# Two-layer hybrid step with modulated norm, convolution branch and recurrent heads

A Trainium2 kernel in Tile, and a series of changes to it. Each change is traced through the code, then its result is given.

The kernel runs two layers over 384 tokens and 2048 channels as one unrolled program under `tc.manual_schedule()`, so each engine receives its instructions in the order of the code. Weight halves arrive by DMA in `w32` tiles, ACT copies their high part, DVE or Pool subtracts the low part, and `mm3` multiplies them with three matmuls into PSUM. A modelled `clock` per engine and the `booked` records decide while the program is built when the generators in `tasks` and the weight conversions are issued. `slot` weaves these around each block of matmuls, and `settle` advances the model until a condition holds. Tile's semaphores order writers and readers, while tags such as `t2` (36 slots) and `pg` (4 PSUM banks) rotate, so the reads that free a slot have to be able to run before the write that takes it.

## The inputs

The reference program's inputs, by name, type and shape:

~~~text
x_prompt: float32 [1, 128, 2048]
x_sample: float32 [1, 256, 2048]
state_delta: float32 [1, 2, 2, 8, 128, 128]
c: float32 [1, 2048]
c_ctx: float32 [2048]
w_mod: float32 [2, 2048, 6144]
b_mod: float32 [2, 6144]
norm_g: float32 [2, 2048]
w_in: float32 [2, 2048, 11296]
conv_a_w: float32 [2, 31, 1024]
conv_a_b: float32 [2, 1024]
ln_a_g: float32 [2, 1024]
ln_a_b: float32 [2, 1024]
w_pa: float32 [2, 1024, 2048]
conv_qkv_w: float32 [2, 3, 3072]
a_log: float32 [2, 2, 8]
dt_bias: float32 [2, 2, 8]
head_norm_g: float32 [2, 128]
w_pb: float32 [2, 1024, 2048]
w_o: float32 [2, 2048, 2048]
final_norm_g: float32 [2048]
~~~

## The kernel

This version passes the check below. Parts that the changes do not touch are left out, as marked.

~~~python
from contextlib import ExitStack
import concourse.bass as bass
import concourse.tile as tile
from concourse import mybir
from concourse._compat import with_exitstack
F32 = mybir.dt.float32
F32R = mybir.dt.float32r
I32 = mybir.dt.int32
AF = mybir.ActivationFunctionType
ALU = mybir.AluOpType
P = 128
D = 2048
KT = D // P
NTOK = 384
NB = 3
CTX = slice(0, 128)
LAT = slice(128, 384)
DEPTH = 2
H = 8
NI = 6
CW = 31
GW = 64
EPS = 1e-6
NEG = -1.0e30
POOL = 4
OPEN = 18
WT = 5
NA = 3
DX = 7
DY = 5
DZ = 12
TP = 33
PD = 4
CX = 4
HNA = 2
MG = 0.3
WL = 1.5
SAME = 0.125
CROSS = 0.2
SLACK = 0.2
RAW_J = (6, 12)
EARLY_J = (1, 2, 4, 6, 8, 10, 11, 12, 14)
START = ("", "eFEE", "FEEE", "FEEE", "FEEE", "FEE", "FEE", "FEE", "F")
FILL = 0.0
PAR = [("norm_g", 16), ("b_mod", 48), ("conv_w", 8 * CW), ("conv_b", 8), ("ln_g", 8),
       ("ln_b", 8), ("cqkv", 24 * 3), ("hn_g", 1), ("a_log", 16), ("dt_bias", 16)]
PAR_OFF = {}
_o = 0
for _n, _w in PAR:
    PAR_OFF[_n] = (_o, _o + _w)
    _o += _w
NPAR = _o
CST = [("ident", 128), ("mask_f", 128), ("mask_b", 128), ("xmask", 64), ("hmask", 32), ("lowneg", 1), ("hsel", 2),
       ("ones", 128), ("sel32", 32), ("sel2", 2)]
CST_OFF = {}
_o = 0
for _n, _w in CST:
    CST_OFF[_n] = (_o, _o + _w)
    _o += _w
NCST = _o
@with_exitstack
def hybrid_step_kernel(ctx: ExitStack, tc: tile.TileContext, x_in, cvec, w_mod, w_modt, w_first, w_in, w_ba,
                       w_p, w_o, params, fin_g, state, consts, tris, y_out, st_out):
    nc = tc.nc
    ctx.enter_context(tc.manual_schedule())
    clock = {"pe": 0.0, "dve": 0.0, "act": 0.0, "pool": 0.0, "sp": 0.0, "dma": 0.0}
    pull = [lambda t: False]
    port = {"dve": [], "pool": []}
    booked = {}
    last = [0.0]
    def size(ap):
        n = 1
        for v in ap.shape[1:]:
            n *= v
        return n
    def region(ap):
        dims = list(ap.ap)
        pst, pn = dims[0]
        off = ap.offset
        f = sum(abs(st) * (n - 1) for st, n in dims[1:]) + 1
        if pst == 0 or ap.tensor.name.startswith(("in_", "out_", "dd", "dx", "gdram", "gpart", "x_spill")):
            return 0, 128, 0, 1 << 30
        return off // pst, off // pst + pn, off % pst, off % pst + f
    def ready(e, outs, ins):
        t = 0.0
        for aps, wr in ((ins, False), (outs, True)):
            for ap in aps:
                a, b, c, d = region(ap)
                for r in booked.get(ap.tensor.name, ()):
                    if r[0] < b and a < r[1] and r[2] < d and c < r[3]:
                        for fin, eng in ((r[4], r[5]), (r[6], r[7]))[:2 if wr else 1]:
                            if eng == e:
                                fin += SAME if e in ("dve", "act", "pool") else -1.0
                            else:
                                fin += CROSS
                            t = max(t, fin)
        return t
    def port_free(e, t):
        for a, b in port["pool" if e == "dve" else "dve"]:
            if a <= t < b:
                return b
        return t
    def on_port(e, ins):
        return e == "pool" or not any(x.tensor.name.startswith(("pm", "pg", "px")) for x in ins)
    def book(e, cost, outs, ins, latency=0.0):
# ... lines 106 to 126 left out
        return fin
    def aps(*a):
        return [x for x in a if isinstance(x, bass.AP)]
    def act(out, in_, func, **k):
        rows_ = aps(k.get("scale"), k.get("bias"))
        c = (0.05 if in_.tensor.name.startswith("p") else 0.093) + 0.093 * len(rows_) + size(in_) * 0.834e-3
        book("act", c, [out] + aps(k.get("accum_out")), [in_] + rows_)
        return nc.scalar.activation(out, in_, func, **k)
    array = [(128, True, True)]
    def mm_(out, lhsT, rhs, start, stop):
        n = size(rhs)
        rows_, cols = lhsT.shape[0], size(lhsT)
        if rhs.dtype == F32R:
            c = (n + 32) / 2400.0
        elif rows_ == 128 and cols == 128:
            c = max(n, 120) / 600.0 + 0.01
        elif rows_ == 128:
            c = n / 2400.0 + 0.01
        else:
            c = 0.03 if rows_ == 32 else 0.05
        shape = (rows_, cols > 32, cols > 64)
        if shape != array[0]:
            c += 0.1
            array[0] = shape
        book("pe", c, [out], [lhsT, rhs])
        return nc.tensor.matmul(out, lhsT, rhs, start=start, stop=stop)
    def transpose(out, in_):
        book("pe", 0.11, [out], [in_])
        nc.tensor.transpose(out, in_, ident)
    filler = []
    filling = [False]
    def one_fill():
        while filler:
            filling[0] = True
            try:
                return next(filler[0]) != "wait"
            except StopIteration:
                filler.pop(0)
            finally:
                filling[0] = False
        return False
    def vec(f, rate=1.04e-3, e="dve", base=0.069):
        def g(**k):
            row = aps(k.get("scalar"), k.get("scalar1"))
            ins = aps(k.get("in0"), k.get("in1"), k.get("in_")) + row
            outs = [k["out"]] + aps(k.get("accum_out"))
            def start():
                t = max(ready(e, outs, ins), clock[e])
                return port_free(e, t) if on_port(e, ins) else t
# ... lines 176 to 192 left out
    def dma(out, in_, q="sp", after=0.0):
        eng = {"sp": nc.sync, "act": nc.scalar, "pool": nc.gpsimd}[q]
        t = clock[q] = max(clock[q], ready(q, [out], [in_]), after)
        n = 1
        for v in out.shape:
            n *= v
        fin = t + n * 4 / 250e3
        if n >= 16384 and in_.tensor.name.startswith("in_"):
            fin = clock["dma"] = max(clock["dma"], t) + n * 4 / 365e3
        book(q, 1.0 if q == "pool" else 0.35, [out], [in_], fin - t + 2.0)
        eng.dma_start(out=out, in_=in_)
    cpool = ctx.enter_context(tc.tile_pool(name="cpool", bufs=1))
    lpool = ctx.enter_context(tc.tile_pool(name="lpool", bufs=1))
    wpool = ctx.enter_context(tc.tile_pool(name="wpool", bufs=3))
    big = ctx.enter_context(tc.tile_pool(name="big", bufs=36))
    tmp = ctx.enter_context(tc.tile_pool(name="tmp", bufs=7))
    hpool = ctx.enter_context(tc.tile_pool(name="hpool", bufs=8))
    sub = ctx.enter_context(tc.tile_pool(name="sub", bufs=1))
    sml = ctx.enter_context(tc.tile_pool(name="sml", bufs=2))
    dram = ctx.enter_context(tc.tile_pool(name="dram", bufs=1, space=bass.MemoryType.DRAM))
    ps_m = ctx.enter_context(tc.tile_pool(name="ps_m", bufs=3, space=bass.MemoryType.PSUM))
    ps_g = ctx.enter_context(tc.tile_pool(name="ps_g", bufs=4, space=bass.MemoryType.PSUM))
    ps_x = ctx.enter_context(tc.tile_pool(name="ps_x", bufs=1, space=bass.MemoryType.PSUM))
    def t2(shape, dt=F32):
        return big.tile(list(shape), dt, tag="t2", name="t2")
    def t1(shape=(P, NTOK), dt=F32):
        return tmp.tile(list(shape), dt, tag="t1", name="t1")
    def h1(shape):
        return hpool.tile(list(shape), F32, tag="h1", name="h1")
    def sm(n, shape, bufs=2):
        return sml.tile(list(shape), F32, tag=n, name=n, bufs=bufs)
    def pm():
        return ps_m.tile([P, NTOK], F32, tag="pm", name="pm")
    banks = []
    def bank_free(n):
        rs = booked.get(n, ())
        return max(max(r[4], r[6]) for r in rs) if any(r[7] for r in rs) else 1e9
    def pg(shape):
        t = ps_g.tile(list(shape), F32, tag="pg", name="pg")
        n = t.tensor.name
        if len(banks) < 4:
            banks.append(n)
        else:
            i = min(range(4), key=lambda j: bank_free(banks[j]))
            f = bank_free(banks[i])
            if f < 1e9:
                booked[n] = [[0, 128, 0, 1 << 30, f, "free", f, ""]]
            banks[i] = n
        return t
    def enough(need):
        return 4 - len(banks) + sum(bank_free(n) + CROSS <= clock["pe"] for n in banks) >= need
    def px(shape):
        return ps_x.tile(list(shape), F32, tag="px", name="px")
    def blk(ap):
        return ap.rearrange("p (b i) -> p b i", b=NB)
    cst = cpool.tile([P, NCST], F32, name="cst")
    par = [cpool.tile([P, NPAR], F32, name=f"par{l}") for l in range(DEPTH)]
    fing = cpool.tile([P, KT], F32, name="fing")
    cv = cpool.tile([P, KT, 2], F32, name="cv")
    def C(n):
        a, b = CST_OFF[n]
        return cst[:, a:b]
    def PR(l, n):
        a, b = PAR_OFF[n]
        return par[l][:, a:b]
# ... lines 258 to 261 left out
    x_spill = dram.tile([KT, P, NTOK], F32, name="x_spill")
    parts = {}
    gpart = dram.tile([DEPTH * 88, P, NTOK], F32, name="gpart")
    gdram = [dram.tile([48, P], F32, name=f"gdram{l}") for l in range(DEPTH)]
    csil = cpool.tile([P, KT, 32], F32, name="csil")
    cth = cpool.tile([P, KT, 2], F32, name="cth")
# ... lines 268 to 271 left out
    modt = [cpool.tile([P, 48, 2], F32, name=f"modt{l}") for l in range(DEPTH)]
    amul = [cpool.tile([P, KT, 2], F32, name=f"amul{l}") for l in range(DEPTH)]
    ghalf = [cpool.tile([P, KT, 2], F32, name=f"ghalf{l}") for l in range(DEPTH)]
    cqh = [PR(l, "cqkv").rearrange("p (a b) -> p a b", b=3) for l in range(DEPTH)]
    cwh = [PR(l, "conv_w").rearrange("p (a b) -> p a b", b=CW) for l in range(DEPTH)]
    def halve(l):
        for n in ("cqkv", "conv_w", "ln_g", "ln_b"):
            ts(out=PR(l, n), in0=PR(l, n), scalar1=0.5, scalar2=None, op0=ALU.mult)
# ... lines 280 to 282 left out
    def need_dma(n):
        while dma_at[0] < min(n, len(halves)):
            h = halves[dma_at[0]]
            h["w"] = wpool.tile([P, 8, P], F32, tag="w32", name="w32", bufs=NW32)
            i = dma_at[0]
            for a, b, src in h["src"] if isinstance(h["src"], list) else ((0, 8, h["src"]),):
                dma(out=h["w"][:, a:b, :], in_=src, after=halves[i - NW32]["freed"] if i >= NW32 else 0.0)
            dma_at[0] += 1
    def convert(h):
        h["hi"] = wpool.tile([P, 8, P], F32R, tag="whi", name="whi", bufs=LA + 1)
        h["lo"] = wpool.tile([P, 8, P], F32R, tag="wlo", name="wlo", bufs=LA + 1)
        act(h["hi"], h["w"], AF.Copy)
    def low_part(h):
        f = ptt if h["pool"] else tt
        f(out=h["lo"], in0=h["w"], in1=h["hi"].bitcast(F32), op=ALU.subtract)
        h["free"] = True
        h["freed"] = clock["pool" if h["pool"] else "dve"] + CROSS
    lowering = [False]
    def next_low():
        h = halves[low_at[0]]
        low_at[0] += 1
        lowering[0] = True
        low_part(h)
        lowering[0] = False
    def one_low(t):
        if low_at[0] >= conv_at[0] or lowering[0] or halves[low_at[0]]["pool"]:
            return False
        h = halves[low_at[0]]
        if port_free("dve", max(clock["dve"], ready("dve", [h["lo"]], [h["w"], h["hi"]]))) >= t - SLACK:
            return False
        next_low()
        return True
    pull[0] = one_low
    def low_parts():
        while low_at[0] < conv_at[0]:
            next_low()
    def weights(cur):
        while conv_at[0] < min(cur + LA + 1, len(halves)):
            i = conv_at[0]
            if i >= NW32 and not halves[i - NW32].get("free"):
                break
            need_dma(i + 1)
            if i > cur and ready("act", [], [halves[i]["w"]]) > max(clock["act"], clock["pe"]) + CX:
                break
            convert(halves[i])
            conv_at[0] += 1
            if i <= cur:
                next_low()
        n = dma_at[0]
        while n < len(halves) and n < conv_at[0] + NW32 and (n < NW32 or halves[n - NW32].get("free")):
            n += 1
        need_dma(n)
    def mm3(acc, h, i, pair, first, last):
        hi, lo = h["hi"][:, i, :], h["lo"][:, i, :]
        mm_(acc, hi, pair[:, 0, :], start=first, stop=False)
        mm_(acc, hi, pair[:, 1, :], start=False, stop=False)
        mm_(acc, lo, pair[:, 0, :], start=False, stop=last)
    def split(pair, src, hi_act=True, lo_eng=None):
        if hi_act:
            act(pair[:, 0, :], src, AF.Copy)
        else:
            vcopy(out=pair[:, 0, :], in_=src)
        (lo_eng or tt)(out=pair[:, 1, :], in0=src, in1=pair[:, 0, :].bitcast(F32), op=ALU.subtract)
    tasks = []
    def spawn(gen, wait=0):
        t = [gen, wait, "v", 1]
        tasks.append(t)
        return t
    def phase(ph):
        for t in list(tasks):
            if t[2] != ph:
                continue
            if ph == "p" and (clock["pe"] < t[1] or not enough(t[3])):
                continue
            if ph == "v" and t[1] > 0:
                t[1] -= 1
                if t[1] > 0:
                    continue
            last[0] = 0.0
            try:
                r = next(t[0])
            except StopIteration:
                tasks.remove(t)
                continue
            matrix = isinstance(r, str)
            t[2] = "p" if matrix else "v"
            t[1] = max(last[0], clock["dve"], clock["act"]) + MG if matrix else (r or 1)
            t[3] = int(r[1:] or 1) if matrix else 1
    def settle(done):
        while not done():
            while one_fill():
                pass
            phase("v")
            clock["pe"] += 1.0
            for e in ("dve", "act"):
                clock[e] = max(clock[e], clock["pe"])
            phase("p")
    def fill():
        while clock["dve"] < clock["pe"] + FILL and one_fill():
            pass
    pending = []
    evicting = [iter(())]
    def finish_eviction():
        for _ in evicting[0]:
            pass
    def flush():
        finish_eviction()
        while pending:
            for _ in pending.pop(0)() or ():
                pass
    def slot(cur, mms):
        phase("v")
        finish_eviction()
        while len(pending) > PD:
            for _ in pending.pop(0)() or ():
                pass
        g = evicting[0] = (pending.pop(0)() if pending else None) or iter(())
        next(g, None)
        low_parts()
        if cur is not None:
            weights(cur)
        load_mods()
        next(g, None)
        mms()
        fill()
        phase("p")
    def mod_job(l, cs):
        w = []
        def load(n):
            for a in ((0, 3, 6), (9, 12, 15))[n]:
                b = min(a + 3, KT)
                t = t2([P, 3, 2, P])
                dma(out=t[:, 0:b - a], in_=w_mod[cs[0]][:, a:b])
                w.append(t)
        def run():
            v = pg([P, 2, P])
            for q in range(2):
                def mms(q=q):
                    for k in range(8 * q, 8 * q + 8):
                        g = 32 * (k % 4)
                        mm_(v[g:g + 32], csil[:, k, :], w[k // 3][:, k % 3], start=(k < 4), stop=(k >= 12))
                slot(last_half[0], mms)
            live[0] -= 6
            spawn(finish(v))
        def finish(v):
            vs = t1([P, 2, P])
            act(vs, v, AF.Copy)
            yield "p"
            o = pg([P, 2, 2])
            for i in range(2):
                mm_(o[:, i, :], vs[:, i, :], C("sel2"), start=True, stop=True)
            yield
            for i, c in enumerate(cs):
                tt(out=modt[l][:, c, :], in0=o[:, i, :],
                   in1=PR(l, "b_mod")[:, c:c + 1].to_broadcast([P, 2]), op=ALU.add)
                if 16 <= c < 32:
                    k = c - 16
                    stt(out=amul[l][:, k, :], in0=modt[l][:, c, :], scalar=1.0,
                        in1=PR(l, "norm_g")[:, k:k + 1].to_broadcast([P, 2]), op0=ALU.add, op1=ALU.mult)
            while "v" not in rs_x:
                yield
            make_hn(l, k)
            live[0] += 1 - (k % 2)
            yield "p"
            ba_mm(k)
            hn_done.add(k)
        return {"w": w, "load": [lambda n=n: load(n) for n in range(2)], "run": run}
    live = [KT // 2 + 1]
    last_half = [-1]
    loads, n_loads = [], [0]
    def load_mods(n=0):
        while n_loads[0] < len(loads) and (
                n_loads[0] < n or live[0] + 3 <= TP and clock["dma"] < clock["pe"] + (DX if n_loads[0] < DZ else DY)):
            loads[n_loads[0]]()
            n_loads[0] += 1
            live[0] += 3
    hn_done = set()
    mod_done = set()
    def mod_rows(groups):
# ... lines 462 to 464 left out
        def load(i):
            if i < len(todo):
                kh, l, c = todo[i]
                tiles[i] = sub.tile([P, 1024], F32, tag="ax", name="wm", bufs=NA)
                dma(out=tiles[i], in_=w_modt[16 * l + (c if l else c - 32), kh],
                    after=clock["dve"] + CROSS if i >= NA else 0.0)
        bc = {}
        def rows_of(kh):
# ... lines 473 to 484 left out
        part = lpool.tile([P, 48, 2, 4], F32, tag="part", name="part", bufs=1)
        junk = px([P, 512])
        for i, (kh, l, c) in enumerate(todo):
# ... lines 488 to 501 left out
            for gl, c0, n in groups:
                if kh == 1 and (l, c) == (gl, c0 + n - 1):
# ... lines 504 to 512 left out
                    mod_done.add((l, c0))
    def sumsq(dst, src, first, eng):
        if first:
            act(dst, src, AF.Square)
        else:
            s = t1()
            act(s, src, AF.Square)
            eng(out=dst, in0=dst, in1=s, op=ALU.add)
    def rsqrt(x, tag, n=NB):
        y, t = sm(tag, [P, NB])[:, 0:n], sm(tag + "t", [P, NB])[:, 0:n]
        k = 0.375
        ts(out=y.bitcast(I32), in0=x.bitcast(I32), scalar1=-0.5, scalar2=1597463007.0, op0=ALU.mult, op1=ALU.add)
        tt(out=t, in0=x, in1=y, op=ALU.mult)
        stt(out=t, in0=t, scalar=-0.5 * k, in1=y, op0=ALU.mult, op1=ALU.mult)
        stt(out=y, in0=t, scalar=1.5 * k, in1=y, op0=ALU.add, op1=ALU.mult)
        tt(out=t, in0=x, in1=y, op=ALU.mult)
        stt(out=t, in0=t, scalar=1.0 / (k * k), in1=y, op0=ALU.mult, op1=ALU.mult)
        stt(out=t, in0=t, scalar=-10.0 / 3, in1=t, op0=ALU.add, op1=ALU.mult)
        stt(out=y, in0=t, scalar=5.0, in1=y, op0=ALU.add, op1=ALU.mult)
        return y
    def rows(acc, n, out, more=None):
        s = pg([P, NB])
        for b in range(NB):
            mm_(s[:, b:b + 1], blk(acc)[:, b, :], ones[:, 0:1], start=True, stop=more is None)
            if more is not None:
                mm_(s[:, b:b + 1], blk(more)[:, b, :], ones[:, 0:1], start=False, stop=True)
        yield
        m = sm("rm", [P, NB])
        ts(out=m, in0=s, scalar1=1.0 / n, scalar2=EPS, op0=ALU.mult, op1=ALU.add)
        r = rsqrt(m, "rr")
        yield "p"
        o = pg([P, NB, P])
        for b in range(NB):
            transpose(o[:, b, :], r[:, b:b + 1].to_broadcast([P, P]))
        yield
        out.append(t1())
        act(out[0], o.rearrange("p b i -> p (b i)"), AF.Copy)
    def now(gen):
        for _ in gen:
            pass
    hn = [None] * KT
    xt = [None] * KT
    xpair = [None] * (KT // 2)
    acc_x = {}
    rs_x = {}
    def load_x0():
        for k2 in range(KT // 2):
            x = t2([P, 2, NTOK])
            dma(out=x, in_=x_in[2 * k2:2 * k2 + 2].rearrange("k p n -> p k n"))
            xt[2 * k2], xt[2 * k2 + 1] = x[:, 0, :], x[:, 1, :]
        acc = tmp.tile([P, NTOK], F32, tag="acc", name="accx", bufs=1)
        for k in range(KT):
            sumsq(acc, xt[k], k == 0, tt)
        acc_x["v"] = acc
    ba = {}
    raw, open_next = {}, []
    def make_raws():
        while (1, 0) not in mod_done:
            yield
        for k in range(8):
            while xt[k] is None:
                yield
            h = t1([P, NTOK + 2])
            for s, sl in ((0, CTX), (1, LAT)):
                act(h[:, sl], xt[k][:, sl], AF.Copy, scale=amul[1][:, k, s:s + 1])
            vcopy(out=h[:, NTOK:], in_=modt[1][:, k, :])
            raw[k] = t2([P, 2, NTOK + 2], F32R)
            split(raw[k], h, False, ptt)
            yield
    def load_ba(l):
        ba["w"] = t2([P, KT, 32])
        dma(out=ba["w"], in_=w_ba[l])
    def make_hn(l, k, lo_eng=ptt):
        if k == 0:
            if l:
                load_ba(l)
            ba["ps"] = px([P, NTOK])
        u, h = t1(), t1()
        for s, sl in ((0, CTX), (1, LAT)):
            stt(out=u[:, sl], in0=xt[k][:, sl], scalar=amul[l][:, k, s:s + 1], in1=rs_x["v"][:, sl],
                op0=ALU.mult, op1=ALU.mult)
            act(h[:, sl], u[:, sl], AF.Identity, bias=modt[l][:, k, s:s + 1])
        hn[k] = t2([P, 2, NTOK], F32R)
        split(hn[k], h, False, lo_eng)
    def ba_mm(k):
        if k % 4 < 3:
            return
        for half in range(2):
            for i in range(k - 3, k + 1):
                g = 32 * (i % 4)
                mm_(ba["ps"][g:g + 32, :], ba["w"][:, i, :], hn[i][:, half, :].bitcast(F32),
                    start=(i < 4 and half == 0), stop=(i >= 12 and half == 1))
    gd = {}
    def gates_small(l):
        bas = t1()
        act(bas, ba["ps"], AF.Copy)
        tri = t2([P, 6, P])
        dma(out=tri, in_=tris)
        yield "p"
        tok = pg([P, NB, 32])
        for b in range(NB):
            mm_(tok[:, b, :], blk(bas)[:, b, :], C("sel32"), start=True, stop=True)
        yield
        def hdb(t):
            return t.rearrange("p (h d b) -> p b d h", h=H, d=2)
        def L(n):
            return lpool.tile([P, 48], F32, tag=n, name=n, bufs=1)
# ... lines 620 to 647 left out
        ea = lpool.tile([P, 16], F32, tag="ea", name="ea", bufs=1)
# ... lines 649 to 662 left out
        def dhb(t):
            return t.rearrange("p (h d b) -> p d h b", h=H, d=2)
# ... lines 665 to 676 left out
        gts = lpool.tile([48, P], F32, tag="gts", name="gts", bufs=1)
# ... lines 678 to 681 left out
        gd["layer"] = l
    def conv3(l, ps, ci, out):
        c = cqh[l]
        y = t1()
# ... lines 686 to 696 left out
    def head_stats(l, hd):
# ... lines 698 to 735 left out
        hd["dec"] = dec
    def head_prep(hd, vs):
        while "dec" not in hd:
            yield
# ... lines 740 to 756 left out
    def invert(l, hd):
        NF = 3
# ... lines 759 to 769 left out
        dd = dram.tile([NI, P, 16], F32, tag="dd", name="dd", bufs=2)
        dma(out=dd.rearrange("n p j -> p n j"), in_=dc)
        yield 2
        NS = 8 * NI
        ax = sub.tile([NS, 16, 16], F32, tag="ax", name="ax", bufs=NA)
        dma(out=ax, in_=dd.rearrange("n (g i) j -> (n g) i j", g=8))
        pset(out=ax.rearrange("p i j -> p (i j)")[:, 0:256:17], value=1.0)
        for j in range(15):
            n, m = 15 - j, j + 1
            o = sub.tile([NS, 64], F32, tag="o", name="o", bufs=1)
# ... lines 780 to 783 left out
        dx = dram.tile([NS, 16, 16], F32, tag="dx", name="dx", bufs=2)
# ... lines 785 to 791 left out
        U = [h1([P, NF, P]) for _ in range(2)]
# ... lines 793 to 807 left out
        def diag(q):
            return slice(32 * q, 32 * q + 32)
# ... lines 810 to 836 left out
        def A(d, n):
            return ap[d][:, n, 0, :]
        def part(p):
            return slice(64 * p, 64 * p + 32), slice(64 * p + 32, 64 * p + 64), slice(64 * p, 64 * p + 64)
# ... lines 841 to 885 left out
    def col(n, h, d, b):
        c = 6 * h + 3 * d + b
        return gd[n][:, c:c + 1]
# ... lines 889 to 900 left out
        def vnew(rhs, blocks):
            p = pg([P, 2, P])
            for d, b in blocks:
                mm_(p[:, d, :], U[d][:, b, :], rhs[d], start=True, stop=True)
            return p
# ... lines 906 to 914 left out
        def update(k, blocks):
            p = pg([P, 2, P])
            for d, b in blocks:
                mm_(p[:, d, :], kv[:, 0, b, :], k[:, d, :], start=True, stop=True)
            return p
# ... lines 920 to 989 left out
    def layer(l):
        L = []
# ... lines 992 to 994 left out
        def main(src, handler):
            def run(hs, at):
                acc = pm()
                for q in range(4):
                    def mms(q=q):
                        for k in range(4 * q, 4 * q + 4):
                            mm3(acc, hs[k // 8], k % 8, hn[k], k == 0, k == KT - 1)
                    slot(at + q // 2, mms)
                pending.append(lambda: handler(acc))
            return {"src": [src[:, 0:8, :], src[:, 8:16, :]], "run": run}
        rooms, more, in_h1 = [8], [], set()
        def room(c):
            if rooms[0]:
                rooms[0] -= 1
                in_h1.add(c)
                return h1([P, NTOK])
            if not more:
                t = t2([P, 2, NTOK])
                live[0] += 1
                more.extend([t[:, 0, :], t[:, 1, :]])
            return more.pop()
        def early_job(spans):
            def run(hs, at):
                n0, todo = 0, []
                for c, k0, k1 in spans:
                    todo += [(c, k, n0 + k - k0, k == k0, k == k1 - 1) for k in range(k0, k1)]
                    n0 += k1 - k0
                accs = {}
                for q in range(2):
                    def mms(q=q):
                        for c, k, n, a, b in todo[4 * q:4 * q + 4]:
                            if a:
                                accs[c] = pg([P, NTOK])
                            mm3(accs[c], hs[0], n, hn[k], a, b)
                    slot(at, mms)
                    for c, k, n, a, b in todo[4 * q:4 * q + 4]:
                        if b:
                            pending.append(lambda c=c, k=k: keep(c, k + 1, accs[c]))
            def keep(c, k, acc):
                if c in parts:
                    tt(out=parts[c], in0=parts[c], in1=acc, op=ALU.add)
                else:
                    parts[c] = room(c)
                    act(parts[c], acc, AF.Copy)
                if k == 8:
                    rooms[0] += c in in_h1
                    dma(out=gpart[c], in_=parts.pop(c), q="pool")
            n0, src = 0, []
            for c, k0, k1 in spans:
# ... lines 1044 to 1046 left out
        def raw_job(c):
            def run(hs, at):
                acc = pg([P, NTOK + 2])
                for q in range(4):
                    def mms(q=q):
                        for k in (2 * q, 2 * q + 1):
                            mm3(acc, hs[0], k, raw[k], k == 0, k == 7)
                    slot(at, mms)
                pending.append(lambda: spawn(keep(acc)) and None)
            def keep(acc):
                t = t1([P, NTOK + 2])
# ... lines 1058 to 1066 left out
        def late_gates(j):
            cs = [56 + j, 72 + j]
            def run(hs, at):
                for w in range(2):
                    acc = pm()
                    sg[j, w] = t1()
                    dma(out=sg[j, w], in_=gpart[88 * l + cs[w]])
                    for q in range(2):
                        def mms(q=q):
                            for k in range(4 * q, 4 * q + 4):
                                mm3(acc, hs[w], k, hn[8 + k], k == 0, k == 7)
                        slot(at + w, mms)
                    pending.append(lambda w=w, acc=acc: end(w, acc))
            def end(w, acc):
                t = sg[j, w]
                tt(out=t, in0=acc, in1=t, op=ALU.add)
                act(t, t, AF.Tanh, scale=0.5)
            return {"src": [w_in[l, c][:, 8:16, :] for c in cs], "run": run}
        def head(h, vs):
            yield from head_prep(hds[h], blk(vs))
            yield from invert(l, hds[h])
# ... lines 1088 to 1092 left out
        def on_k(h):
            def f(ps):
                hds[h] = {"h": h, "kq": t2([P, NB, 2, P])}
                yield from conv3(l, ps, 8 + h, hds[h]["kq"][:, :, 0, :])
            return f
        def on_q(h):
            def f(ps):
                yield from conv3(l, ps, h, hds[h]["kq"][:, :, 1, :])
                spawn(head_stats(l, hds[h]), 1)
            return f
        def on_v(h):
            def f(ps):
                vs = t1()
                yield from conv3(l, ps, 16 + h, blk(vs))
                spawn(head(h, vs), 1)
            return f
        def on_glu(t):
            def f(ps):
                st["th"] = t1()
                act(st["th"], ps, AF.Tanh, scale=0.5)
            return f
        def on_val(t):
            def f(ps):
                x = t1()
                stt(out=x, in0=st["th"], scalar=1.0, in1=ps, op0=ALU.add, op1=ALU.mult)
# ... lines 1118 to 1123 left out
        def conv31(t, x, y):
# ... lines 1125 to 1149 left out
            if t == order[0]:
                st["sum"] = tmp.tile([P, NTOK], F32, tag="acc", name="lnsum", bufs=1)
# ... lines 1152 to 1155 left out
        def lnorm():
# ... lines 1157 to 1164 left out
            acc = tmp.tile([P, NTOK], F32, tag="acc", name="lnsum", bufs=1)
# ... lines 1166 to 1185 left out
        ua, ob = [None] * 8, [None] * 8
        def silu_times(ps, other, dst, t):
            y, th = t1(), t1()
            act(y, ps, AF.Copy, scale=0.5)
# ... lines 1190 to 1202 left out
        def on_z(t):
            return lambda ps: silu_times(ps, lambda: ont[t], ob, t)
        def on_az(t):
            return lambda ps: silu_times(ps, lambda: cu[t] if t < st["ln_done"] else None, ua, t)
# ... lines 1207 to 1212 left out
        def first_half(i):
            def run(hs, at):
                if i == 0:
                    st["acc"] = [pm(), pm(), pm(), pg([P, NTOK])]
                for q in range(2):
                    k = 2 * i + q
                    if l == 0:
                        settle(lambda: k in hn_done)
                    else:
                        settle(lambda: "open" in st)
                        if k + HNA < KT:
                            make_hn(l, k + HNA)
                    def mms(k=k, q=q):
                        if l:
                            ba_mm(k)
                        for n in range(4):
                            mm3(st["acc"][n], hs[0], 4 * q + n, hn[k], k == 0, k == KT - 1)
                    slot(at, mms)
                if i == 7:
                    spawn(gates_small(l))
                    fs = [on_glu(order[0]), on_val(order[0]), on_k(0), on_q(0)]
                    for n in range(4):
                        pending.append(lambda n=n: fs[n](st["acc"][n]))
# ... lines 1236 to 1254 left out
        def on_gate(j, which):
            def f(ps):
                sg[j, which] = t1()
                act(sg[j, which], ps, AF.Tanh, scale=0.5)
            return f
        def split_mg(k):
            mh[k] = t2([P, 2, NTOK], F32R)
            split(mh[k], mg[k], lo_eng=ptt if k % 4 == 1 else None)
        def merge(j):
            def run(hs, at):
                accs = [pm(), pm()]
                for q in range(4):
                    def mms(q=q):
                        src = ua if q < 2 else ob
                        settle(lambda: all(src[4 * (q % 2) + k] is not None for k in range(4)))
                        for k in range(4):
                            kk = 4 * (q % 2) + k
                            mm3(accs[q // 2], hs[q // 2], kk, src[kk], kk == 0, kk == 7)
                    if q == 3:
                        pending.append(lambda: one(accs[0]))
                    if j == KT - 1:
                        for k in ((0, 1, 2), (3, 4, 5), (6, 7, 8), (9, 10, 11))[q]:
                            split_mg(k)
                    slot(at + q // 2, mms)
                pending.append(lambda: two(accs[1]))
# ... lines 1280 to 1301 left out
        def outp(j):
            def run(hs, at):
                if j == 0:
                    settle(lambda: (l, 32) in mod_done)
                if j % 2 == 0:
                    st["x"] = t2([P, 2, NTOK])
                    src = x_in if l == 0 else x_spill
                    dma(out=st["x"], in_=src[j:j + 2].rearrange("k p n -> p k n"))
                xp = st["x"]
                if l == DEPTH - 1 and j == KT - 1:
                    return close(hs, at, xp)
                a = pm()
                for q in range(4):
                    def mms(q=q):
                        for k in range(4 * q, 4 * q + 4):
                            mm3(a, hs[k // 8], k % 8, mh[k], k == 0, k == KT - 1)
                    slot(at + q // 2, mms)
                pending.append(lambda: resid(a, xp))
            def resid(a, xp):
# ... lines 1321 to 1325 left out
                if j == 0:
                    acc_x["v"] = tmp.tile([P, NTOK], F32, tag="acc", name="accx", bufs=1)
# ... lines 1328 to 1340 left out
            def close(hs, at, xp):
# ... lines 1342 to 1344 left out
                for s, sl in ((0, CTX), (1, LAT)):
                    a = pm()
                    for q in range(4):
                        def mms(q=q):
                            for k in range(4 * q, 4 * q + 4):
                                mm3(a[:, sl], hs[k // 8], k % 8, mh[k][:, :, sl], k == 0, k == KT - 1)
# ... lines 1351 to 1358 left out
                for g in gens:
                    now(g)
            def finish(s, sl, a):
                xo, c0, nb = xt[j], sl.start // P, (sl.stop - sl.start) // P
                stt(out=xo[:, sl], in0=a[:, sl], scalar=ghalf[l][:, j, s:s + 1], in1=xo[:, sl],
                    op0=ALU.mult, op1=ALU.add)
                sq = t1()
                act(sq[:, sl], xo[:, sl], AF.Square)
                act(xo[:, sl], xo[:, sl], AF.Copy, scale=fing[:, j:j + 1])
                yield
                t = pg([P, nb])
                for b in range(nb):
                    for n, v in enumerate((acc_x["v"], sq)):
                        mm_(t[:, b:b + 1], blk(v)[:, c0 + b, :], ones[:, 0:1], start=n == 0, stop=n == 1)
                m = sm("rm", [P, NB])
                ts(out=m[:, 0:nb], in0=t, scalar1=1.0 / D, scalar2=EPS, op0=ALU.mult, op1=ALU.add)
                r = rsqrt(m[:, 0:nb], "rr", nb)
                yield
                o = pg([P, nb, P])
                for b in range(nb):
                    transpose(o[:, b, :], r[:, b:b + 1].to_broadcast([P, P]))
                rs = o.rearrange("p b i -> p (b i)")
                far = t1()
                if s:
                    act(far[:, sl], rs, AF.Copy)
                for n, i in enumerate((0, 3, 1, 2, 6, 4, 5, 7) if s else range(8)):
                    pool = s and i in (3, 6)
                    for k in (2 * i, 2 * i + 1):
                        (ptt if pool else tt)(out=xt[k][:, sl], in0=xt[k][:, sl], in1=far[:, sl] if pool else rs,
                                              op=ALU.mult)
                    dma(out=y_out[2 * i:2 * i + 2][:, :, sl].rearrange("k p n -> p k n"), in_=xpair[i][:, :, sl],
                        q="act" if s and n % 2 else "sp")
                    if n == 3 and not s:
                        yield
            def store(xp):
                yield
                dma(out=x_spill[j - 1:j + 1].rearrange("k p n -> p k n"), in_=xp)
            return {"src": [w_o[l, j][:, 0:8, :], w_o[l, j][:, 8:16, :]], "run": run, "ease": j > 0}
        for j in range(KT):
            L.append(outp(j))
        return first, L, (open_layer if l else early_job), raw_job
    def rows_task():
        rs = []
        yield "p"
        yield from rows(acc_x["v"], D, rs, acc_x.pop("more", None))
        rs_x["v"] = rs[0]
    (f0, l0, early_job, _), (f1, l1, open_layer, raw_job) = layer(0), layer(1)
    cs = [56 + 16 * which + j for j in EARLY_J for which in range(2)]
    at = {c: 0 for c in cs}
    def next_spans(top):
        spans, left = [], 8
        while left:
            begun = [c for c in cs if 0 < at[c] < 8]
            fresh = [c for c in cs if at[c] == 0 and len(begun) < OPEN]
            c = max(begun + fresh[:1], key=lambda c: min(top, 8) - at[c])
            n = min(left, min(top, 8) - at[c])
            spans.append((c, at[c], at[c] + n))
            at[c] += n
# ... lines 1417 to 1422 left out
    for i in range(9):
        for n in START[i]:
            top = 2 * i - (n == "e")
            start.append(dict(f0[i - 1] if n == "F" else early_job(next_spans(top)), top=top))
    assert all(n == 8 for n in at.values()), at
    seq += start + l0
    l0[55]["after"] = lambda: filler.append(mod_rows([(0, 32, 16), (1, 0, 32)]))
    raws = [raw_job(56 + 16 * w + j) for j in RAW_J for w in range(2)]
    seq += raws + f1 + l1
    l1[55]["after"] = lambda: filler.append(mod_rows([(1, 32, 16)]))
    open_next.append(open_layer)
    easy = 0
    for j in seq:
        j["h"] = [{"src": s, "pool": False} for s in j["src"]]
        if j.get("ease") and POOL:
            easy += 1
            j["h"][-1]["pool"] = easy % POOL == 0
        j["at"] = len(halves)
        halves.extend(j["h"])
    loads.extend(f for j in mods for f in j["load"])
    load_x0()
    load_mods(2)
    load_ba(0)
    need_dma(1)
    load_mods(4)
    spawn(rows_task())
    n_mod = 0
    for j in start:
        last_half[0] = j["at"] - 1
        while n_mod < KT:
            load_mods(2 * n_mod + 2)
            t_mod = ready("pe", [], mods[n_mod]["w"])
            t_job = 1e9 if n_mod < j["top"] else max(
                ready("pe", [], [hn[k]]) if k in hn_done else clock["pe"] + WT for k in range(j["top"]))
            if t_mod > max(t_job, clock["pe"]):
                break
            mods[n_mod]["run"]()
            n_mod += 1
        settle(lambda: len(hn_done) >= j["top"])
        j["run"](j["h"], j["at"])
    assert n_mod == KT
    halve(0)
    dma(out=par[1], in_=params[1])
    dma(out=fing, in_=fin_g)
    l0[55]["before"] = lambda: halve(1)
    for j in seq[len(start):]:
        if j is raws[0]:
            settle(lambda: len(raw) == 8)
        if "before" in j:
            j["before"]()
# ... lines 1473 to 1475 left out
def _consts():
# ... lines 1477 to 1479 left out
    def put(n, v):
        a, b = CST_OFF[n]
        c[:, a:b] = v
# ... lines 1483 to 1492 left out
    put("sel32", np.tile(np.eye(32), (4, 1)))
# ... lines 1494 to 1499 left out
def _tris():
    import numpy as np
    m, i = np.arange(P)[:, None], np.arange(P)[None, :]
    f, b = (m <= i) * 1.0, (m >= i) * 1.0
    t = [f - (m <= 63), b - (m >= 64), f, b, m > i, m < i]
    return np.ascontiguousarray(np.stack(t, axis=1).astype(np.float32).reshape(P, 6, P))
def _first(w):
    import numpy as np
    cols = (8 + 4, 4, 32, 24)
    f = np.stack([w[:, :, P * c:P * c + P] for c in cols], axis=2)
    f = f.reshape(DEPTH, 8, 2, P, 4, P).transpose(0, 1, 3, 2, 4, 5)
    return np.ascontiguousarray(f.reshape(DEPTH, 8, P, 8, P))
def _chunks(w, n):
    import numpy as np
    d, k, m = w.shape
    return np.ascontiguousarray(w.reshape(d, k // P, P, m // n, n).transpose(0, 3, 2, 1, 4))
def _lay_out(a):
    import numpy as np
    def ch(v, *rest):
        return np.swapaxes(v.reshape(DEPTH, -1, P), 1, 2)
# ... lines 1520 to 1550 left out
def kernel(**inputs):
# ... lines 1552 to 1557 left out
    for n, v in laid.items():
        arrays[f"in_{n}_dram"] = v
        args.append(nc.dram_tensor(f"in_{n}_dram", v.shape, mybir.dt.from_np(v.dtype), kind="ExternalInput").ap())
    for i, shape in enumerate(((KT, P, NTOK), (DEPTH, 2, H, P, P))):
        args.append(nc.dram_tensor(f"out_{i}_dram", shape, F32, kind="ExternalOutput").ap())
# ... lines 1563 to 1568 left out
~~~

## The check

Each version is built for the chip and then run in the instruction-level simulator with its race detector on. The run must end, and the outputs must be finite and agree with the reference within bounds. A version can fail by a data race (a PSUM bank conflict among them), a semaphore race, a deadlock, NaN or inf, wrong values, a read of memory that it has not written, or a refusal by the build. The simulator fills memory that was never written with NaN and refuses most reads of bytes that still belong to an earlier tile. Tile gives a tile its slot at its first write; tiles of one tag take their slots in the order in which the code first writes them, while other ready work may be reordered; a deadlock over slots is found when the kernel is built.

## Change 1, to the kernel above

This one passes the check and is taken as given; some later changes start from it.

~~~diff
--- before.py
+++ after.py
@@ -31,7 +31,7 @@
 DZ = 12
 TP = 33
 PD = 4
-CX = 4
+CX = 1
 HNA = 2
 MG = 0.3
 WL = 1.5
@@ -40,7 +40,7 @@
 SLACK = 0.2
 RAW_J = (6, 12)
 EARLY_J = (1, 2, 4, 6, 8, 10, 11, 12, 14)
-START = ("", "eFEE", "FEEE", "FEEE", "FEEE", "FEE", "FEE", "FEE", "F")
+START = ("", "eeFE", "FEEE", "FEEE", "FEEE", "FEE", "FEE", "FEE", "F")
 FILL = 0.0
 PAR = [("norm_g", 16), ("b_mod", 48), ("conv_w", 8 * CW), ("conv_b", 8), ("ln_g", 8),
        ("ln_b", 8), ("cqkv", 24 * 3), ("hn_g", 1), ("a_log", 16), ("dt_bias", 16)]
@@ -376,30 +376,40 @@
             clock["pe"] += 1.0
             for e in ("dve", "act"):
                 clock[e] = max(clock[e], clock["pe"])
+            if low_at[0] < len(halves):
+                weights(at_half[0])
+                low_parts()
             phase("p")
     def fill():
         while clock["dve"] < clock["pe"] + FILL and one_fill():
             pass
     pending = []
+    at_half = [-1]
     evicting = [iter(())]
     def finish_eviction():
         for _ in evicting[0]:
             pass
+        evicting[0] = ()
     def flush():
         finish_eviction()
         while pending:
             for _ in pending.pop(0)() or ():
                 pass
+    def free_bank():
+        while len(banks) == 4 and min(map(bank_free, banks)) >= 1e9 and (pending or evicting[0]):
+            finish_eviction()
+            evicting[0] = (pending.pop(0)() if pending else None) or ()
     def slot(cur, mms):
         phase("v")
         finish_eviction()
         while len(pending) > PD:
             for _ in pending.pop(0)() or ():
                 pass
-        g = evicting[0] = (pending.pop(0)() if pending else None) or iter(())
+        g = evicting[0] = iter((pending.pop(0)() if pending else None) or ())
         next(g, None)
         low_parts()
         if cur is not None:
+            at_half[0] = cur
             weights(cur)
         load_mods()
         next(g, None)
@@ -415,30 +425,29 @@
                 dma(out=t[:, 0:b - a], in_=w_mod[cs[0]][:, a:b])
                 w.append(t)
         def run():
+            free_bank()
             v = pg([P, 2, P])
-            for q in range(2):
-                def mms(q=q):
-                    for k in range(8 * q, 8 * q + 8):
-                        g = 32 * (k % 4)
-                        mm_(v[g:g + 32], csil[:, k, :], w[k // 3][:, k % 3], start=(k < 4), stop=(k >= 12))
-                slot(last_half[0], mms)
+            def mms():
+                for k in range(KT):
+                    g = 32 * (k % 4)
+                    mm_(v[g:g + 32], csil[:, k, :], w[k // 3][:, k % 3], start=(k < 4), stop=(k >= 12))
+            slot(last_half[0], mms)
             live[0] -= 6
             spawn(finish(v))
         def finish(v):
             vs = t1([P, 2, P])
             act(vs, v, AF.Copy)
             yield "p"
-            o = pg([P, 2, 2])
+            o = pg([P, 2, P])
             for i in range(2):
-                mm_(o[:, i, :], vs[:, i, :], C("sel2"), start=True, stop=True)
+                transpose(o[:, i, :], vs[:, i, :])
             yield
-            for i, c in enumerate(cs):
-                tt(out=modt[l][:, c, :], in0=o[:, i, :],
-                   in1=PR(l, "b_mod")[:, c:c + 1].to_broadcast([P, 2]), op=ALU.add)
-                if 16 <= c < 32:
-                    k = c - 16
-                    stt(out=amul[l][:, k, :], in0=modt[l][:, c, :], scalar=1.0,
-                        in1=PR(l, "norm_g")[:, k:k + 1].to_broadcast([P, 2]), op0=ALU.add, op1=ALU.mult)
+            k = cs[0]
+            m = modt[l][:, k:k + 17:16, :]
+            vsum(out=m, in_=o.rearrange("p i (g c) -> p i c g", g=4)[:, :, 0:2, :], axis=mybir.AxisListType.X, op=ALU.add)
+            tt(out=m, in0=m, in1=PR(l, "b_mod")[:, k:k + 17:16].unsqueeze(2).to_broadcast([P, 2, 2]), op=ALU.add)
+            stt(out=amul[l][:, k, :], in0=modt[l][:, 16 + k, :], scalar=1.0,
+                in1=PR(l, "norm_g")[:, k:k + 1].to_broadcast([P, 2]), op0=ALU.add, op1=ALU.mult)
             while "v" not in rs_x:
                 yield
             make_hn(l, k)
@@ -546,7 +555,8 @@
             transpose(o[:, b, :], r[:, b:b + 1].to_broadcast([P, P]))
         yield
         out.append(t1())
-        act(out[0], o.rearrange("p b i -> p (b i)"), AF.Copy)
+        rs_x["ps"] = o.rearrange("p b i -> p (b i)")
+        act(out[0], rs_x["ps"], AF.Copy)
     def now(gen):
         for _ in gen:
             pass
@@ -556,14 +566,20 @@
     acc_x = {}
     rs_x = {}
     def load_x0():
+        big_x = []
         for k2 in range(KT // 2):
             x = t2([P, 2, NTOK])
             dma(out=x, in_=x_in[2 * k2:2 * k2 + 2].rearrange("k p n -> p k n"))
             xt[2 * k2], xt[2 * k2 + 1] = x[:, 0, :], x[:, 1, :]
-        acc = tmp.tile([P, NTOK], F32, tag="acc", name="accx", bufs=1)
-        for k in range(KT):
-            sumsq(acc, xt[k], k == 0, tt)
-        acc_x["v"] = acc
+            big_x.append(x)
+        acc = t2([P, 2, NTOK])
+        for k in range(0, KT, 2):
+            x = big_x[k // 2]
+            s = t2([P, 2, NTOK]) if k else acc
+            act(s, x, AF.Square)
+            if k:
+                tt(out=acc, in0=acc, in1=s, op=ALU.add)
+        acc_x["v"], acc_x["more"] = acc[:, 0, :], acc[:, 1, :]
     ba = {}
     raw, open_next = {}, []
     def make_raws():
@@ -589,7 +605,7 @@
             ba["ps"] = px([P, NTOK])
         u, h = t1(), t1()
         for s, sl in ((0, CTX), (1, LAT)):
-            stt(out=u[:, sl], in0=xt[k][:, sl], scalar=amul[l][:, k, s:s + 1], in1=rs_x["v"][:, sl],
+            stt(out=u[:, sl], in0=xt[k][:, sl], scalar=amul[l][:, k, s:s + 1], in1=rs_x["ps" if l else "v"][:, sl],
                 op0=ALU.mult, op1=ALU.mult)
             act(h[:, sl], u[:, sl], AF.Identity, bias=modt[l][:, k, s:s + 1])
         hn[k] = t2([P, 2, NTOK], F32R)
@@ -1024,6 +1040,7 @@
                     def mms(q=q):
                         for c, k, n, a, b in todo[4 * q:4 * q + 4]:
                             if a:
+                                free_bank()
                                 accs[c] = pg([P, NTOK])
                             mm3(accs[c], hs[0], n, hn[k], a, b)
                     slot(at, mms)
@@ -1398,9 +1415,11 @@
             L.append(outp(j))
         return first, L, (open_layer if l else early_job), raw_job
     def rows_task():
-        rs = []
+        rs, more = [], acc_x.pop("more", None)
         yield "p"
-        yield from rows(acc_x["v"], D, rs, acc_x.pop("more", None))
+        while ready("pe", [], aps(acc_x["v"], more)) > clock["pe"]:
+            yield "p"
+        yield from rows(acc_x["v"], D, rs, more)
         rs_x["v"] = rs[0]
     (f0, l0, early_job, _), (f1, l1, open_layer, raw_job) = layer(0), layer(1)
     cs = [56 + 16 * which + j for j in EARLY_J for which in range(2)]
~~~

## Change 2, on top of change 1

~~~diff
--- before.py
+++ after.py
@@ -316,8 +316,9 @@
     def low_parts():
         while low_at[0] < conv_at[0]:
             next_low()
+    hold = [True]
     def weights(cur):
-        while conv_at[0] < min(cur + LA + 1, len(halves)):
+        while not hold[0] and conv_at[0] < min(cur + LA + 1, len(halves)):
             i = conv_at[0]
             if i >= NW32 and not halves[i - NW32].get("free"):
                 break
@@ -609,7 +610,13 @@
                 op0=ALU.mult, op1=ALU.mult)
             act(h[:, sl], u[:, sl], AF.Identity, bias=modt[l][:, k, s:s + 1])
         hn[k] = t2([P, 2, NTOK], F32R)
-        split(hn[k], h, False, lo_eng)
+        if hold[0]:
+            hold[0] = False
+            weights(-1)
+            split(hn[k], h, False, tt)
+            low_parts()
+        else:
+            split(hn[k], h, False, lo_eng)
     def ba_mm(k):
         if k % 4 < 3:
             return
@@ -1461,9 +1468,9 @@
     loads.extend(f for j in mods for f in j["load"])
     load_x0()
     load_mods(2)
+    need_dma(2)
+    load_mods(4)
     load_ba(0)
-    need_dma(1)
-    load_mods(4)
     spawn(rows_task())
     n_mod = 0
     for j in start:
~~~

The change blocks weight conversion with `hold` until the first `make_hn`, which then converts and lowers halves around its own split, and moves `load_ba(0)` after the early loads. Two things are to be checked: whether `hold[0]` is cleared before any `mm3` needs a half's `hi` and `lo`, and whether `ba["w"]` gets its `t2` slot in the new write order before `ba_mm` reads it.

`weights` converts nothing while `hold[0]` is set. The first job is an `e` with `top` 1, and `settle(lambda: len(hn_done) >= j["top"])` stands before its `run`. `hn_done.add(k)` comes after `make_hn(l, k)`, and the first such call clears `hold[0]`, calls `weights(-1)` and ends with `low_parts()`. The `mod_job` slots that run earlier multiply `csil` with `w` and use no half. In each job's `slot`, `low_parts()` lowers what is converted. Then `weights(cur)` converts every half up to `cur`, because the `CX` break applies only to `i > cur`, and `next_low()` lowers it. So `hi` and `lo` are written ahead of `mm3`.

Ahead of `ba["w"]` the code takes 8 `t2` tiles for x, 1 for `acc`, 7 for `s` and 3 for each of 4 loads, which is 28. `ba["w"]` is the 29th of 36 and waits for no release. `ba_mm` returns early until `k` is 3, so its first matmul comes after four `make_hn` calls, and Tile orders the DMA write before it.

Verdict: it passes the check.

Result: the version passed the check.

## Change 3, on top of change 1

~~~diff
--- before.py
+++ after.py
@@ -376,15 +376,11 @@
             clock["pe"] += 1.0
             for e in ("dve", "act"):
                 clock[e] = max(clock[e], clock["pe"])
-            if low_at[0] < len(halves):
-                weights(at_half[0])
-                low_parts()
             phase("p")
     def fill():
         while clock["dve"] < clock["pe"] + FILL and one_fill():
             pass
     pending = []
-    at_half = [-1]
     evicting = [iter(())]
     def finish_eviction():
         for _ in evicting[0]:
@@ -409,7 +405,6 @@
         next(g, None)
         low_parts()
         if cur is not None:
-            at_half[0] = cur
             weights(cur)
         load_mods()
         next(g, None)
@@ -1040,7 +1035,6 @@
                     def mms(q=q):
                         for c, k, n, a, b in todo[4 * q:4 * q + 4]:
                             if a:
-                                free_bank()
                                 accs[c] = pg([P, NTOK])
                             mm3(accs[c], hs[0], n, hn[k], a, b)
                     slot(at, mms)
~~~

The change takes the weight conversion out of `settle`, drops `at_half`, and removes the `free_bank` call before `early_job` allocates an accumulator. Two things are to be checked: whether the first `e` job's eight `pg` accumulators each find a bank whose read is issued before the write that needs it, and whether `slot` alone converts and lowers every half before `mm3` reads it.

The first `e` job has `top` 1, so its eight spans hold one chunk each. Its first `mms` writes four `pg` tiles and four `keep` calls are queued. The next `slot` runs one, and `mms` writes four more tiles, three of them ahead of the `keep` that frees their bank. With all entries at 1e9, `pg` overwrites `banks[0]` each time, so the list forgets unread tiles. The second `e` job leaves seven `keep` pending.

The following `mod_job` runs one in `free_bank` and three in `slot`. Three accumulators stay unread and `v` holds the fourth bank. The list shows tiles just read, so `enough(1)` passes, and `phase("p")` lets an earlier `finish` transpose into a new `o`. That needs a `keep` copy or `act(vs, v, AF.Copy)` on ACT. The next `phase("v")` first issues `make_hn`'s `AF.Identity`, which waits for `modt` and so for `o`. ScalarE's queue is strict FIFO (the Trainium skill, "PSUM — Partial Sum Buffer"), so the circle closes.

`slot` does convert and lower every half up to `cur`.

Verdict: it deadlocks.

Result: the version deadlocked.

~~~text
DeadlockException: Deadlock detected!
Tile pg_454 (needed by I-455, InstMatmult from kernel.py::155) is waiting for a slot of tag 'pg' (without tag= or offset=, a tile's tag is its name) of pool 'ps_g' (bufs=4); all of that tag's slots are held by pg_413, pg_417, pg_421, pg_432.
If the tiles on a line above must be live at the same time, raise bufs= for their tag or give some of them another tag.
  line 1576, in kernel: with tile.TileContext(nc) as tc:
~~~

## Change 4, on top of change 1

~~~diff
--- before.py
+++ after.py
@@ -31,7 +31,7 @@
 DZ = 12
 TP = 33
 PD = 4
-CX = 1
+CX = 4
 HNA = 2
 MG = 0.3
 WL = 1.5
@@ -376,15 +376,11 @@
             clock["pe"] += 1.0
             for e in ("dve", "act"):
                 clock[e] = max(clock[e], clock["pe"])
-            if low_at[0] < len(halves):
-                weights(at_half[0])
-                low_parts()
             phase("p")
     def fill():
         while clock["dve"] < clock["pe"] + FILL and one_fill():
             pass
     pending = []
-    at_half = [-1]
     evicting = [iter(())]
     def finish_eviction():
         for _ in evicting[0]:
@@ -409,7 +405,6 @@
         next(g, None)
         low_parts()
         if cur is not None:
-            at_half[0] = cur
             weights(cur)
         load_mods()
         next(g, None)
~~~

The change sets `CX` back to 4 and removes the weight conversion and `at_half` from `settle`, leaving `free_bank` in place. Two things are to be checked: whether `weights(cur)` and `next_low` in `slot` produce `hi` and `lo` of each half before its `mm3`, and whether conversions queued earlier on ACT never stand ahead of a read that frees a buffer they wait for.

`slot` calls `low_parts()`, which lowers every converted half, and then `weights(cur)`. There the `CX` break needs `i > cur`, and the other break needs an earlier half that is not `free`, which `low_parts()` has just excluded for `i` up to `cur`. So half `cur` is converted and lowered before `mms` runs. In `main`, `slot(at + q // 2, mms)` and `hs[k // 8]` name the same half.

A conversion of half `i` waits for its `whi` slot and for its DMA, and its low part for the `wlo` slot. Both tags have `LA + 1` slots and `i` is at most `cur + LA`, so the slot belonged to half `cur - 1` or earlier, whose `mm3` reads are already issued. The DMA takes a `w32` slot only when `halves[n - NW32]` is `free`, a mark that `low_part` sets once both reads of that tile are issued. All that a conversion waits for stands earlier in the code, so no read behind it on ACT is among it. `free_bank` likewise puts the accumulators' reads ahead of the writes that reuse their banks.

Verdict: it passes the check.

Result: the version passed the check.

## Change 5, on top of change 2

~~~diff
--- before.py
+++ after.py
@@ -50,8 +50,9 @@
     PAR_OFF[_n] = (_o, _o + _w)
     _o += _w
 NPAR = _o
-CST = [("ident", 128), ("mask_f", 128), ("mask_b", 128), ("xmask", 64), ("hmask", 32), ("lowneg", 1), ("hsel", 2),
-       ("ones", 128), ("sel32", 32), ("sel2", 2)]
+CST = [("ident", 128), ("ones", 128), ("mask_f", 128), ("mask_b", 128), ("xmask", 64), ("hmask", 32), ("lowneg", 1),
+       ("hsel", 2), ("sel32", 32), ("sel2", 2)]
+NC1, NP1 = 256, 64
 CST_OFF = {}
 _o = 0
 for _n, _w in CST:
@@ -428,11 +429,15 @@
         def run():
             free_bank()
             v = pg([P, 2, P])
-            def mms():
-                for k in range(KT):
+            def mms(a=0, b=KT):
+                for k in range(a, b):
                     g = 32 * (k % 4)
                     mm_(v[g:g + 32], csil[:, k, :], w[k // 3][:, k % 3], start=(k < 4), stop=(k >= 12))
-            slot(last_half[0], mms)
+            if cs[0]:
+                slot(last_half[0], mms)
+            else:
+                for a in range(0, KT, 3):
+                    slot(last_half[0], lambda a=a: mms(a, min(a + 3, KT)))
             live[0] -= 6
             spawn(finish(v))
         def finish(v):
~~~

The change reorders the entries of `CST`, adds the constants `NC1` and `NP1`, and spreads the matmuls of the first `mod_job` over six slots. Two things are to be checked: whether `v` keeps its bank and its accumulation across the six slots while `phase` runs other tasks, and whether every writer and reader of `cst` takes its columns from `CST_OFF`.

For `cs[0]` equal to 0 the loop over `range(0, KT, 3)` makes six slots, the last with one matmul. `v` is the first `pg` tile. Between the slots `phase` resumes `rows_task`, which takes two more, `s` and `o`, and `finish(v)` is spawned only after the sixth slot. That is three tiles for four banks, so no bank is reused while `v` is open. Matmul `k` writes `v[g:g + 32]` with `g = 32 * (k % 4)`, and `start` is set for `k` 0 to 3, once per quadrant. The Trainium skill ("PSUM — Partial Sum Buffer") says such a start clears bits only in its own bank and the quadrants it writes. Neither `s` and `o` in other banks nor the start of `k` 3 in the second slot disturbs the other sums.

`CST_OFF` is built from the reordered list. `put` fills `c[:, a:b]` and `C` returns `cst[:, a:b]`, both from `CST_OFF[n]`. The widths are the same ten numbers, so `NCST` and the shape of `cst` are unchanged. `NC1` and `NP1` are two integers.

Verdict: it passes the check.

Result: the version passed the check.

## Change 6, on top of change 4

~~~diff
--- before.py
+++ after.py
@@ -31,7 +31,7 @@
 DZ = 12
 TP = 33
 PD = 4
-CX = 4
+CX = 1
 HNA = 2
 MG = 0.3
 WL = 1.5
@@ -385,23 +385,18 @@
     def finish_eviction():
         for _ in evicting[0]:
             pass
-        evicting[0] = ()
     def flush():
         finish_eviction()
         while pending:
             for _ in pending.pop(0)() or ():
                 pass
-    def free_bank():
-        while len(banks) == 4 and min(map(bank_free, banks)) >= 1e9 and (pending or evicting[0]):
-            finish_eviction()
-            evicting[0] = (pending.pop(0)() if pending else None) or ()
     def slot(cur, mms):
         phase("v")
         finish_eviction()
         while len(pending) > PD:
             for _ in pending.pop(0)() or ():
                 pass
-        g = evicting[0] = iter((pending.pop(0)() if pending else None) or ())
+        g = evicting[0] = (pending.pop(0)() if pending else None) or iter(())
         next(g, None)
         low_parts()
         if cur is not None:
@@ -420,7 +415,6 @@
                 dma(out=t[:, 0:b - a], in_=w_mod[cs[0]][:, a:b])
                 w.append(t)
         def run():
-            free_bank()
             v = pg([P, 2, P])
             def mms():
                 for k in range(KT):
@@ -1035,7 +1029,6 @@
                     def mms(q=q):
                         for c, k, n, a, b in todo[4 * q:4 * q + 4]:
                             if a:
-                                free_bank()
                                 accs[c] = pg([P, NTOK])
                             mm3(accs[c], hs[0], n, hn[k], a, b)
                     slot(at, mms)
~~~

The change sets `CX` to 1, deletes `free_bank` with both its calls, and restores the earlier handling of `evicting`. Two things are to be checked: whether the reads that free `pg` banks are issued before the `eeFE` jobs and `mod_job` write their next accumulators, and whether `slot` and `finish_eviction` run each pending eviction exactly once.

Each `e` job has eight spans of one chunk, and its two `mms` write four `pg` tiles each. One `keep` of the first four runs between them, so three tiles are written ahead of the read that frees their bank. `pg` then finds every entry at 1e9 and overwrites `banks[0]` again and again, and unread tiles vanish from the list. After the second `e` job seven `keep` are pending. The next `mod_job` takes `v`, and its `slot` runs three until `PD`, 4, are left, then one more. Three accumulators are unread and `v` fills the fourth bank.

`banks` still names tiles just read, so `enough(1)` is true, and `phase("p")` resumes an earlier `finish` that transposes into `o`. PE waits for a bank. The three `keep` copies and `act(vs, v, AF.Copy)` come later on ACT, behind the `AF.Identity` of `make_hn` that the next `phase("v")` issues. This waits for `modt`, which `vsum` makes from `o`. ACT works in order, so no bank is ever freed.

Evictions do run once: `pop(0)` removes each, and an exhausted generator yields nothing more.

Verdict: it deadlocks.

Result: the version deadlocked.

~~~text
DeadlockException: Deadlock detected!
Tile pg_454 (needed by I-455, InstMatmult from kernel.py::155) is waiting for a slot of tag 'pg' (without tag= or offset=, a tile's tag is its name) of pool 'ps_g' (bufs=4); all of that tag's slots are held by pg_413, pg_417, pg_421, pg_431.
If the tiles on a line above must be live at the same time, raise bufs= for their tag or give some of them another tag.
  line 1570, in kernel: with tile.TileContext(nc) as tc:
~~~

## Change 7, on top of change 2

~~~diff
--- before.py
+++ after.py
@@ -410,7 +410,6 @@
         next(g, None)
         low_parts()
         if cur is not None:
-            at_half[0] = cur
             weights(cur)
         load_mods()
         next(g, None)
@@ -426,13 +425,13 @@
                 dma(out=t[:, 0:b - a], in_=w_mod[cs[0]][:, a:b])
                 w.append(t)
         def run():
-            free_bank()
             v = pg([P, 2, P])
-            def mms():
-                for k in range(KT):
-                    g = 32 * (k % 4)
-                    mm_(v[g:g + 32], csil[:, k, :], w[k // 3][:, k % 3], start=(k < 4), stop=(k >= 12))
-            slot(last_half[0], mms)
+            for q in range(2):
+                def mms(q=q):
+                    for k in range(8 * q, 8 * q + 8):
+                        g = 32 * (k % 4)
+                        mm_(v[g:g + 32], csil[:, k, :], w[k // 3][:, k % 3], start=(k < 4), stop=(k >= 12))
+                slot(last_half[0], mms)
             live[0] -= 6
             spawn(finish(v))
         def finish(v):
~~~

The change stops `slot` from updating `at_half`, removes `free_bank` from `mod_job`'s `run`, and issues its matmuls in two slots. Two things are to be checked: whether a bank with its read already issued is available when `v` is first written, and whether each half is still converted and lowered before its `mm3` when `settle` calls `weights` with -1.

`early_job` still calls `free_bank`, so the second `e` job ends with four unread accumulators and four `keep` pending. `run` then calls `pg` for `v` with all entries at 1e9, and `min` returns place 0. The first of the four accumulators stands at place 1: `s` of `rows` had that place and was read before the first `v` at place 0, so each group began there. Its `slot` pops one `keep`, as four is not above `PD`, and this reads that first accumulator. `v` takes its bank; three accumulators and `v` now fill all four.

Place 1 still lists the tile just read, so after the first eight matmuls `enough(1)` passes and an earlier `finish` transposes into `o`. It needs a `keep` copy or `act(vs, v, AF.Copy)`. Both come on ACT behind the `AF.Identity` of `make_hn` from the next `phase("v")`, which needs `modt` and so `o`. The circle is closed.

The halves are safe: `slot` still calls `weights(cur)` itself, and `weights(-1)` in `settle` only converts fewer ahead.

Verdict: it deadlocks.

Result: the version deadlocked.

~~~text
DeadlockException: Deadlock detected!
Tile pg_440 (needed by I-441, InstMatmult from kernel.py::155) is waiting for a slot of tag 'pg' (without tag= or offset=, a tile's tag is its name) of pool 'ps_g' (bufs=4); all of that tag's slots are held by pg_414, pg_420, pg_425, pg_429.
If the tiles on a line above must be live at the same time, raise bufs= for their tag or give some of them another tag.
  line 1588, in kernel: with tile.TileContext(nc) as tc:
~~~
